# A change to a kernel

A Trainium2 kernel in raw Bass. Each change is traced through the code before it is run; then its result is given, and at the end why.

## The inputs

From the reference program:

~~~python
D_MODEL = 1024
BATCH = 1
SEQ = 256
DEPTH = 2
CHUNK = 64
Q_BLOCK = 128
NORM_EPS = 1e-6
RWKV_HEADS = 8
RWKV_HEAD_DIM = 64
RWKV_WIDTH = RWKV_HEADS * RWKV_HEAD_DIM
DECAY_LORA = 64
ICLR_LORA = 64
GATE_LORA = 128
DECAY_SCALE = math.exp(-0.5)
LNX_EPS = 64e-5
MLA_HEADS = 8
Q_LORA = 384
KV_LORA = 256
QK_NOPE = 64
QK_ROPE = 32
V_HEAD = 64
ROPE_THETA = 10000.0
D_FF = 2816
N_EXPERTS = 8
TOP_K = 2
D_FF_EXPERT = 3584
N_DENSE = (DEPTH + 1) // 2
N_MOE = DEPTH // 2
SHIFT_SIZES = (RWKV_WIDTH, RWKV_WIDTH, RWKV_WIDTH, DECAY_LORA, ICLR_LORA, GATE_LORA)
REST_SIZES = (Q_LORA, KV_LORA, QK_ROPE, D_MODEL, D_MODEL)
SHIFT_WIDTH = sum(SHIFT_SIZES)
IN_WIDTH = SHIFT_WIDTH + sum(REST_SIZES)
HEAD_DIM = 64
A_HEADS = 8
IDX_HEADS = 4
IDX_DIM = 64
TOPK_MAX = 256
B_HEADS = 4
B_VDIM = 2 * HEAD_DIM
D_A = A_HEADS * HEAD_DIM
D_B = B_HEADS * B_VDIM
FFN_HIDDEN = -(-8 * D_MODEL // (3 * 256)) * 256
EPS = 1e-6
DENSE_Q_BLOCK = 128
SPARSE_Q_BLOCK = 32
POS_OFFSET_MAX = 4096
def setup_inputs(seed=0):
    out = dict(first_inputs(seed))
    for name, value in second_inputs(seed + 1).items():
        if name != "x":
            out[name + "_2"] = value
    return out
def setup_inputs(seed=0):
    import zlib
    import numpy as np
    out = dict(_drawn_inputs(seed))
    spreads = {}
    factors = {'a0': 3.275,
     'k_k': 4.222,
     'lnx_g': 3.534,
     'lnx_b': 4.752,
     'q_norm': 7.506,
     'kv_norm': 3.501,
     'router_b': 3.096,
     'a_q_norm_2': 8.0,
     'a_k_norm_2': 8.0,
     'idx_k_norm_2': 3.684,
     'b_q_norm_2': 4.416,
     'b_k_norm_2': 4.991,
     'b_subln_2': 3.488}
    for name, (base, spread) in spreads.items():
        noise = np.random.default_rng([zlib.crc32(name.encode()), seed]).standard_normal(out[name].shape)
        drawn = base * np.exp(spread * noise) if base else spread * noise
        out[name] = __import__('jax').numpy.asarray(drawn.astype(out[name].dtype))
    for name, factor in factors.items():
        out[name] = (out[name] * factor).astype(out[name].dtype)
    return out
~~~

## The kernel

This version passes the check below. Parts that the changes do not touch are left out, as marked.

~~~python
import math
from contextlib import ExitStack
import numpy as np
import concourse.bass as bass
import concourse.mybir as mybir
F32 = mybir.dt.float32
I32 = mybir.dt.int32
ALU = mybir.AluOpType
ACT = mybir.ActivationFunctionType
AX = mybir.AxisListType
P = 128
T = 256
TT = T // P
D = 1024
KD = D // P
# ... lines 16 to 22 left out
SHIFT_M = 14
# ... lines 24 to 27 left out
FW = 256
SLOTS = 6
NB = 4
# ... lines 31 to 37 left out
STRIP = 32
# ... lines 39 to 46 left out
NSTAT, NDYN = len(STATIC), NS - len(STATIC)
LATE = NS * STRIP - 3 * STRIP
FE = 512
CHUNKS_E = FF_E // FE
WIDE = 5
# ... lines 52 to 100 left out
GATES_AT = {"B": [[0, 1], [2, 3], [4], [5, 6], [7]], "A": [[8], [9], [10], [11], [12], [13], [14], [15], []]}
# ... lines 102 to 154 left out
        self.n, self.pos, self.done, self.per = n, 0, [0] * n, 0
# ... lines 156 to 163 left out
        self.before, self.per = list(self.done), per
# ... lines 165 to 167 left out
        self.done = [b + trips * (d - b) for b, d in zip(self.before, self.done)]
def build(nc, A, out):
    ctx = ExitStack()
    with ctx:
        def sb(name, shape, dt=F32):
            return ctx.enter_context(nc.sbuf_tensor(name, shape, dt))
        def sem(name):
            return ctx.enter_context(nc.semaphore(name))
        ring = sb("ring", [P, SLOTS, 2048])
# ... lines 177 to 182 left out
        w4 = sb("w4", [P, 20 * 1024])
        sh = sb("sh", [P, SHIFT_M, T])
        qa = sb("qa", [P, 6, T])
        sg = sb("sg", [P, 16, T])
# ... lines 187 to 194 left out
        small = sb("small", [P, 128])
        pc = sb("pc", [P, RJ, NCH])
        iwt = sb("iwt", [P, TT, 4])
        up = sb("up", [P, 2, 512])
# ... lines 199 to 203 left out
        ring_loaded = [sem(f"ring_loaded{i}") for i in range(SLOTS)]
# ... lines 205 to 207 left out
        dve_step, act_step = sem("dve_step"), sem("act_step")
        silu_ready = sem("silu_ready")
# ... lines 210 to 215 stand in the diff
        wide_loaded = [sem(f"wide_loaded{i}") for i in range(WIDE)]
        wide_used = [sem(f"wide_used{i}") for i in range(WIDE)]
# ... lines 218 to 221 left out
        h_ready = sem("h_ready")
        headscaled = sem("headscaled")
        halves_swapped = sem("halves_swapped")
# ... lines 225 to 240 left out
        roped = sem("roped")
# ... lines 242 to 262 left out
        token_sums_ready, first_copied = sem("token_sums_ready"), sem("first_copied")
        ysub = sem("ysub")
        sent, heard, used_banks = {}, {}, {}
        def one(name):
            sent[name] = sent.get(name, 0) + 1
            return 1
        def counts_of(who):
            reg, steps = [None], [0]
            def count(k, per):
                return k + reg[0] * per if per else k
            def next_of(name, per=1):
                k = heard[who, name] = heard.get((who, name), 0) + per
                return k
            def read_out(key):
                b, k, per = used_banks[key]
                return drained[b], count(k + 1, per)
            def full(key):
                b, k, per = used_banks[key]
                return filled[b], count(k + 1, per)
            def stepped():
                steps[0] += 1
                return steps[0]
            return reg, count, next_of, read_out, full, stepped
        def psum_of(key):
            return area[used_banks[key][0]]
        def reader_of(key):
            return drained[used_banks[key][0]]
        W4 = w4[:, :]
        def slot4(i, n=1):
            return W4[:, i * 1024:(i + n) * 1024]
# ... lines 293 to 296 left out
        def c(name, lo=0, hi=None):
# ... lines 298 to 308 left out
        def col2(l, name, j=0, n=1):
            i = l * V2_ROWS + V2[name] + j
            return pv[:, 2, i:i + n]
# ... lines 312 to 325 left out
        Z4, T4, Loff = [chunk_heads(2), chunk_heads(15)], [chunk_heads(3), chunk_heads(14)], [chunk_heads(6), chunk_heads(1)]
# ... lines 327 to 346 left out
        FT = FF // P
        hidden = tiles(0, FT)
        hidden_sums = W4[:, FT * T:2 * FT * T]
        h_sums = W4[:, 2 * FT * T:2 * FT * T + 2048].rearrange("p (i k t) -> p i k t", i=4, t=P)
# ... lines 351 to 354 left out
        DOWN_PARTS = [(0, 4), (8, 4), (16, 3)]
        UP_UNITS, DOWN_UNITS = 2 * (FF // FW - 1), D // FW
        UNIT_PIECES = UP_UNITS + DOWN_UNITS * len(DOWN_PARTS)
        def hidden_sums_of(j):
            k0, half = DOWN_PARTS[j]
            return hidden_sums[:, k0 * T:k0 * T + 4 * half * P].rearrange("p (i k t) -> p i k t", i=4, t=P)
        def halves_of_tokens(src, half):
            lo, hi = src[:, 0:half, :], src[:, half:2 * half, :]
            return lo[:, :, 0:P], lo[:, :, P:T], hi[:, :, 0:P], hi[:, :, P:T]
        def weight_sums_of(n, half):
            return weight_sums[n % 2][:, 0:4 * half * P].rearrange("p (i k t) -> p i k t", i=4, t=P)
        def unit_of_piece(n):
            if n < UP_UNITS:
# ... lines 368 to 374 stand in the diff
        wide_at = y_at + NJ * D
        wide = [ring[:, 2 * i:2 * i + 2, :].rearrange("p a n -> p (a n)") for i in range(3)] + \
            [W4[:, wide_at + 4096 * i:wide_at + 4096 * (i + 1)] for i in range(2)]
        h_nat = sg[:, 0:8, :].rearrange("p (a k) t -> p a (k t)", a=TT)
        pick_in = sh[:, 0:6, :].rearrange("p j t -> p (j t)").rearrange("p (a s) -> p a s", a=TT)
        pick_out = sh[:, 6:12, :]
# ... lines 381 to 384 left out
        hid_e = sg[:, 0:12, :].rearrange("p (j b) t -> p j (b t)", j=NJ)
        copies = [sg[:, 12:16, :].rearrange("p (b m) t -> p b (m t)", b=2), up]
# ... lines 387 to 400 left out
        avn, bvn = (slot4(i).rearrange("p (a n) -> p a n", a=TT) for i in (10, 11))
        sq2, rs2, rtmp = sh[:, 0:4, :], sh[:, 4:8, :], sh[:, 8:12, :]
        rl = W4[:, 12 * 1024:12 * 1024 + 1536].rearrange("p (h n) -> p h n", h=4)
        sc, wk, gt, eq = (W4[:, 14 * 1024 + i * 384:14 * 1024 + (i + 1) * 384] for i in range(4))
        selm = W4[:, 14 * 1024 + 1536:14 * 1024 + 1920]
        cs_ = W4[:, 13 * 1024 + 512:13 * 1024 + 896]
        sm2, pT2 = (slot4(i)[:, 0:768].rearrange("p (b n) -> p b n", b=2) for i in (16, 17))
        pb2 = W4[:, 0:1536].rearrange("p (b n) -> p b n", b=4)
# ... lines 409 to 414 stand in the diff
        ahead, expert_of, taken, nth, keyed = (table(EXPERTS, EXPERTS) for _ in range(5))
# ... lines 416 to 423 left out
        logit_parts = sg[:, 12, :]
        router = dict(lg=lambda a: small[:, 32 + 8 * a:40 + 8 * a], m8=lambda a: small[:, 48 + 8 * a:56 + 8 * a],
# ... lines 426 to 435 left out
        def _(pe):
            reg, count, next_of, read_out, full, stepped = counts_of("pe")
            banks, beside, slots = Turns(NB), ([3], [0] * 4), Turns(SLOTS)
            release, wide_release = [], []
            def mm(o, lhsT, rhs, start=True, stop=True, last=False, skip=False):
                ins = nc.tensor.matmul(o, lhsT, rhs, start=start, stop=stop, skip_group_check=skip)
                if wide_release and not last:
                    ins.then_inc(wide_used[wide_release.pop(0)], 1)
                elif release and not last:
                    ins.then_inc(ring_used[release.pop(0)], 1)
                return ins
            def take(key):
                b, k, per = used_banks[key] = banks.next()
                if k or per:
                    pe.wait_ge(drained[b], count(k, per))
                return bank[b], filled[b]
# ... lines 452 to 478 left out
            def contract(o, kt, lhs, rhs):
                for k in range(kt):
                    ins = mm(o, lhs(k), rhs(k), k == 0, k == kt - 1, last=k == kt - 1)
                return ins
# ... lines 483 to 508 left out
            def attention(tag, q_of, k_of, v_of, rows, take_scores, beside=None, first=None):
                sm, pb, pT, oT, mask, scale, n, comps = attention_plan(tag)
                def scores(us):
                    ts = [take_scores(tag + ("s", u)) for u in us]
                    for (t, _), u in zip(ts, us):
                        mm(t[:, 0:P], q_of(u, 0), k_of(u, P), last=True)
                    for (t, f), u in zip(ts, us):
                        mm(t[:, P:3 * P], q_of(u, 1), k_of(u, T), last=True).then_inc(f, 1)
                def scores_ahead(hd):
                    if tag[0] == "B":
                        scores([2 * hd, 2 * hd + 1])
                    elif tag[0] == "mla":
                        scores([hd])
                    elif hd % 2 == 0:
                        scores([hd, hd + 1])
                scores_ahead(0)
                scores_ahead(1)
                if first:
                    first()
                if beside:
                    beside(-1)
                for hd in range(n):
                    if hd + 2 < n:
                        scores_ahead(hd + 2)
                    pe.wait_ge(probs, next_of("probs"))
                    t, f = take(tag + ("t", hd))
                    p = pb[:, hd * comps % (2 * comps), :]
                    for i in range(3):
                        ins = nc.tensor.transpose(t[:, i * P:(i + 1) * P], p[:, i * P:(i + 1) * P], ident)
                    ins.then_inc(f, 1)
                    if beside:
                        beside(hd)
                    t, f = take(tag + ("o", hd))
                    pe.wait_ge(*read_out(tag + ("t", hd)))
                    o = t[rows(hd), 0:T]
                    mm(o, v_of(hd, 0), pT[:, hd % 2, 0:T], True, False, last=True, skip=True)
                    mm(t[rows(hd), P:T], v_of(hd, 1), pT[:, hd % 2, T:T + P], False, True, last=True,
                       skip=True).then_inc(f, 1)
# ... lines 547 to 669 left out
            def fold_mods():
                t, f = take_at(("mods",), 0)
                s, uses = mod_at_slot[23]
# ... lines 673 to 687 left out
            def seven_products(key, parts_of, unit, behind=None):
                (a, full_a), (b, full_b) = take_at(key + ("a",), 2 * (unit % 4)), (None, None)
                for part, (n, half, src, sums, ready) in enumerate(parts_of):
# ... lines 691 to 695 left out
                    B11, B12, B21, B22 = halves_of_tokens(src, half)
                    W = weight_sums_of(n, half)
                    def product(o, left, right, opens, done=None):
                        for k in range(half):
                            ins = mm(o, left(k), right[:, k, :], opens and first and k == 0, final and k == half - 1,
                                     last=done is not None and k == half - 1, skip=True)
                        if done is not None:
                            ins.then_inc(done, 1)
# ... lines 704 to 727 left out
                def behind(n):
                    pass_mods(n + 2)
                    if mods and n == UNIT_PIECES - 2:
                        folded_columns()
# ... lines 732 to 901 left out
            for l in range(2):
# ... lines 903 to 925 left out
                def fold_late(i):
                    s, uses = late_at_slot[i]
# ... lines 928 to 1145 left out
                def roped_query(u, a):
                    if u == 2 and a == 0:
                        pe.wait_ge(*read_out(("kn_", l, 3)))
                    if u == 4 and a == 0:
                        pe.wait_ge(roped, next_of("roped"))
# ... lines 1151 to 1169 left out
            for l in range(2):
# ... lines 1171 to 1181 left out
                def between(u):
# ... lines 1183 to 1191 left out
                        head_sums(3)
                    elif u == 22:
# ... lines 1194 to 1207 stand in the diff
                def beside_a(hd):
                    gate_tiles("A", hd)
# ... lines 1210 to 1252 left out
                pe.wait_ge(roped, next_of("roped"))
# ... lines 1254 to 1279 left out
        def _(act):
            reg, count, next_of, read_out, full, stepped = counts_of("act")
            def fn(o, i, f, **kw):
                return nc.scalar.activation(o, i, f, **kw)
            def square_pair(p):
                fn(sq[:, 2 * p:2 * p + 2, :], x[:, 2 * p:2 * p + 2, :], ACT.Square).then_inc(x_squared, one("x_squared"))
            def root(keys, buf, n, eps=0):
                at = 0
                for key, w in keys:
                    act.wait_ge(*full(key))
                    fn(buf[:, at:at + w, :], psum_of(key)[:, 0:w * T].rearrange("p (j t) -> p j t", t=T), ACT.Sqrt,
                       scale=1.0 / n, bias=c("eps", eps, eps + 1)).then_inc(reader_of(key), 1)
                    at += w
            def logs(keys, buf, n, eps):
                at = 0
                for key, w in keys:
                    act.wait_ge(*full(key))
                    fn(buf[:, at:at + w, :], psum_of(key)[:, 0:w * T].rearrange("p (j t) -> p j t", t=T), ACT.Ln,
                       scale=1.0 / n, bias=c("eps", eps, eps + 1)).then_inc(reader_of(key), 1)
# ... lines 1299 to 1324 left out
            def scale_late(i):
                s, uses = late_at_slot[i]
                act.wait_ge(ring_loaded[s], uses * 16)
                for k in range(KD // 2, KD):
                    w = ring[:, s, k * T:(k + 1) * T]
                    ins = fn(w, w, ACT.Copy, scale=cpad[:, k, 11:12])
                ins.then_inc(late_scaled, 1)
            def shift_h(shifts):
# ... lines 1333 to 1339 stand in the diff
                        act.wait_ge(scores_max, next_of("scores_max"))
                        b, st = u % 2, 12 + 2 * (u % 2)
                        p = pb[:, u % (2 * comps), :]
                        fn(p[:, 0:P], sm[:, b, 0:P], ACT.Exp, bias=small[:, st:st + 1],
                                accum_out=small[:, st + 4:st + 5]).then_inc(act_step, 1)
                        act.wait_ge(act_step, stepped())
                        fn(p[:, P:3 * P], sm[:, b, P:3 * P], ACT.Exp, bias=small[:, st + 1:st + 2],
                                accum_out=small[:, st + 5:st + 6]).then_inc(exps, one("exps"))
                    if beside:
                        beside(hd)
                    if hd:
# ... lines 1351 to 1356 stand in the diff
                weighted_sum(tag, n - 2)
                if beside:
                    beside(n + 1)
                weighted_sum(tag, n - 1)
            def turned(tag, hd):
                sm, pb, pT, oT, mask, scale, n, comps = attention_plan(tag)
                act.wait_ge(*full(tag + ("t", hd)))
                nc.scalar.activation(pT[:, hd % 2, 0:384], psum_of(tag + ("t", hd))[:, 0:384], ACT.Copy
# ... lines 1365 to 1376 left out
            def scale_mods(first, last):
                for n in range(first, last):
                    s, uses = mod_at_slot[n]
                    act.wait_ge(ring_loaded[s], uses * 16)
# ... lines 1381 to 1384 left out
            def fast_ffn(key, squares, mods=False):
                for m in range(2):
                    act.wait_ge(*full(key + (0, m)))
                    fn(sh[:, m, :], psum_of(key + (0, m))[:, 0:T], ACT.Silu).then_inc(silu_ready, 1)
# ... lines 1389 to 1391 left out
                for n in range(UP_UNITS + DOWN_UNITS):
                    unit, to = key + ("unit", n), parts[n % 3]
# ... lines 1394 to 1401 left out
                    fn(to[:, 7, :], psum_of(unit + ("a",))[:, 0:P], ACT.Copy).then_inc(first_copied, one("first_copied"))
# ... lines 1403 to 1636 left out
            for l in range(2):
# ... lines 1638 to 1647 left out
                def between(u):
# ... lines 1649 to 1673 left out
                    elif u == 20:
                        act.wait_ge(*read_out(("tr", l, 7)))
# ... lines 1676 to 1697 stand in the diff
                nat, u = 0, 0
                for _, n, kind in B2_PIECES:
                    if kind == "gate":
                        break
                    if kind == "nat":
                        for a in range(TT):
                            act.wait_ge(*full(("nat", l, nat, a)))
                            nc.scalar.activation((avn, bvn)[nat // 2][:, a, (nat % 2) * 256:(nat % 2) * 256 + 256], psum_of(("nat", l, nat, a))[:, 0:n], ACT.Copy
# ... lines 1706 to 1709 left out
                    elif kind == "idx":
# ... lines 1711 to 1715 left out
                        for a in range(TT):
                            act.wait_ge(*full(("iw", l, a)))
                            nc.scalar.activation(iwt[:, a, :], psum_of(("iw", l, a))[:, 0:4], ACT.Copy, scale=0.5
# ... lines 1719 to 1721 left out
                    else:
                        for m in range(2):
                            act.wait_ge(*full(("tr", l, kind + m)))
                            nc.scalar.activation(qk[:, kind + m, :], psum_of(("tr", l, kind + m))[:, 0:T], ACT.Copy
                                                 ).then_inc(reader_of(("tr", l, kind + m)), 1)
                            between(u)
# ... lines 1728 to 1738 stand in the diff
            next_of("x_ready", 4)
            for g in range(2):
                for a in range(TT):
                    act.wait_ge(*full(("out", a, g)))
                    nc.scalar.activation(h[:, 2 * (2 * a + g):2 * (2 * a + g) + 2, :].rearrange("p j t -> p (j t)"), psum_of(("out", a, g))[:, 0:512], ACT.Copy
# ... lines 1744 to 1750 left out
        def _(dve):
# ... lines 1752 to 1754 left out
            def tt(o, a, b, op):
                return V.tensor_tensor(o, a, b, op)
# ... lines 1757 to 1760 left out
            MUL, ADD, SUB = ALU.mult, ALU.add, ALU.subtract
# ... lines 1762 to 1827 left out
            def attention(tag, lam=None, beside=None):
                sm, pb, pT, oT, mask, scale, n, comps = attention_plan(tag)
                def scaled(u):
                    b, st = u % 2, 12 + 2 * (u % 2)
                    dve.wait_ge(*full(tag + ("s", u)))
                    t = psum_of(tag + ("s", u))
                    stt(sm[:, b, :], t[:, 0:384], scale, mask, MUL, ADD).then_inc(reader_of(tag + ("s", u)), 1)
                    dve.wait_ge(*read_out(tag + ("s", u)))
                    V.tensor_reduce(small[:, st:st + 1], sm[:, b, 0:P], AX.X, ALU.max)
                    V.tensor_reduce(small[:, st + 1:st + 2], sm[:, b, P:3 * P], AX.X, ALU.max).then_inc(dve_step, 1)
                    dve.wait_ge(dve_step, stepped())
                    ts(small[:, st:st + 2], small[:, st:st + 2], -1.0).then_inc(scores_max, one("scores_max"))
                def normed(u):
                    st = 16 + 2 * (u % 2)
                    p = pb[:, u % (2 * comps), :]
                    dve.wait_ge(exps, next_of("exps"))
                    V.reciprocal(small[:, st + 4:st + 6], small[:, st:st + 2]).then_inc(dve_step, 1)
                    dve.wait_ge(dve_step, stepped())
                    r = small[:, st + 4:st + 6]
                    if comps == 2 and u % 2:
                        ts(r, r, lam).then_inc(dve_step, 1)
                        dve.wait_ge(dve_step, stepped())
                        p0 = pb[:, (u - 1) % (2 * comps), :]
                        stt(p0[:, 0:P], p[:, 0:P], r[:, 0:1], p0[:, 0:P], MUL, ADD)
                        stt(p0[:, P:3 * P], p[:, P:3 * P], r[:, 1:2], p0[:, P:3 * P], MUL, ADD).then_inc(probs, one("probs"))
                    else:
                        ts(p[:, 0:P], p[:, 0:P], r[:, 0:1])
                        ins = ts(p[:, P:3 * P], p[:, P:3 * P], r[:, 1:2])
                        if comps == 1:
                            ins.then_inc(probs, one("probs"))
                        else:
                            ins.then_inc(dve_step, 1)
                            dve.wait_ge(dve_step, stepped())
                scaled(0)
                for u in range(n * comps):
                    if u + 1 < n * comps:
                        scaled(u + 1)
                    normed(u)
                    if beside and u % comps == comps - 1:
                        beside(u // comps)
            def pick(s, m, k, gt_, eq_, cum_, st):
# ... lines 1869 to 1872 left out
                V.tensor_reduce(small[:, st:st + 1], gt_, AX.X, ADD).then_inc(dve_step, 1)
                dve.wait_ge(dve_step, stepped())
                ts(small[:, st:st + 1], small[:, st:st + 1], -1.0, float(k)).then_inc(dve_step, 1)
                dve.wait_ge(dve_step, stepped())
                n = s.shape[-1]
                V.tensor_tensor_scan(cum_, c("reset")[:, 1:2].to_broadcast([P, n]), eq_, 0.0, MUL, ADD).then_inc(dve_step, 1)
                dve.wait_ge(dve_step, stepped())
                ts(cum_, cum_, small[:, st:st + 1], op0=ALU.is_le).then_inc(dve_step, 1)
# ... lines 1881 to 1885 left out
            def folded_sums():
                dve.wait_ge(*full(("mod_columns",)))
                t = psum_of(("mod_columns",))
                for w, dst in enumerate((mod_next, mod_last)):
                    ins = tt(dst[:, :].rearrange("p (q m) -> p q m", m=2),
                             t[:, 24 * w:24 * w + 24].rearrange("p (m q) -> p q m", m=2),
                             col1(1, f"ada_b{w}", 0, 24).rearrange("p (q m) -> p q m", m=2), ADD)
                ins.then_inc(reader_of(("mod_columns",)), 1)
# ... lines 1894 to 1906 stand in the diff
                if i == 0:
                    dve.wait_ge(*full(("g", 0, RJ - 1)))
                dve.wait_ge(ring_loaded[s], uses * 16)
# ... lines 1910 to 1921 left out
            def add_half(n, width):
# ... lines 1923 to 1927 left out
                to = ring[:, s, 0:width] if width > 256 else mod_part[n]
# ... lines 1929 to 1934 left out
            def fast_ffn(key, add_to_x, mods=False):
                loaded = {}
                def weights(n):
# ... lines 1938 to 1941 left out
                    A11, A12 = w[:, 0:half, 0:P], w[:, half:2 * half, 0:P]
                    A21, A22 = w[:, 0:half, P:FW], w[:, half:2 * half, P:FW]
                    return A11, A12, A21, A22, weight_sums_of(n, half), ring_loaded[s], until
                def first_sum(n):
                    A11, A12, A21, A22, S, arrived, until = weights(n)
# ... lines 1947 to 1949 left out
                    tt(S[:, 0], A21, A22, ADD).then_inc(dve_step, 1)
                    loaded[n] = stepped()
                def middle_sums(n):
                    A11, A12, A21, A22, S, _, _ = weights(n)
                    tt(S[:, 2], A11, A21, SUB)
                    dve.wait_ge(dve_step, loaded[n])
                    tt(S[:, 1], S[:, 0], A11, SUB).then_inc(dve_step, 1)
                    loaded[n] = stepped()
                def last_sum(n):
                    A11, A12, A21, A22, S, _, _ = weights(n)
                    dve.wait_ge(dve_step, loaded[n])
                    tt(S[:, 3], A12, S[:, 1], SUB).then_inc(weight_sums_ready, one("weight_sums_ready"))
                def from_first_bank(u):
                    unit, to = key + ("unit", u), parts[u % 3]
                    bank_a = psum_of(unit + ("a",)).rearrange("p (i t) -> p i t", t=P)
                    dve.wait_ge(first_copied, next_of("first_copied"))
                    tt(to[:, 0:6:5, :], to[:, 7:8, :].to_broadcast([P, 2, P]), bank_a[:, 1:3, :], ADD).then_inc(dve_step, 1)
                    dve.wait_ge(dve_step, stepped())
                    tt(to[:, 4, :], to[:, 5, :], bank_a[:, 3, :], ADD).then_inc(reader_of(unit + ("a",)), 1)
                def seventh_product(u):
                    unit, to = key + ("unit", u), parts[u % 3]
                    bank_b = psum_of(unit + ("b",))
                    dve.wait_ge(*read_out(unit + ("a",)))
                    dve.wait_ge(*full(unit + ("b",)))
                    tt(to[:, 3:7:3, :], to[:, 4:6, :], bank_b[:, 0:P].unsqueeze(1).to_broadcast([P, 2, P]), ADD).then_inc(dve_step, 1)
                    loaded["seventh"] = stepped()
                def other_quarters(u):
                    unit, to = key + ("unit", u), parts[u % 3]
                    dve.wait_ge(dve_step, loaded["seventh"])
                    tt(to[:, 1:3, :], to[:, 4:7:2, :], psum_of(unit + ("b",))[:, P:3 * P].rearrange("p (i t) -> p i t", t=P),
                       ADD).then_inc(reader_of(unit + ("b",)), 1)
                def gated(u):
# ... lines 1982 to 1985 left out
                    ins = tt(hidden[:, 2 * q:2 * q + 2, :].rearrange("p j t -> p (j t)"),
                             parts[(u - 1) % 3][:, 0:4, :].rearrange("p i t -> p (i t)"),
                             parts[u % 3][:, 0:4, :].rearrange("p i t -> p (i t)"), MUL)
                    for j, (k0, half) in enumerate(DOWN_PARTS):
# ... lines 1990 to 1996 stand in the diff
                            gated(u)
# ... lines 1998 to 2004 stand in the diff
                for m in range(2):
# ... lines 2006 to 2008 left out
                    tt(hidden[:, m, :], psum_of(key + (0, m))[:, T:2 * T], sh[:, m, :], MUL).then_inc(reader_of(key + (0, m)), 1)
                before = None
                for n in range(UNIT_PIECES):
# ... lines 2012 to 2014 left out
                    if before is not None:
# ... lines 2016 to 2065 left out
            def on_picks(a, static, dyn, own, op):
                shape = [P, NSTAT // 3, 3, STRIP]
                dst = static_slots(pick_in[:, a, :]).rearrange("p j (c i) -> p j c i", i=STRIP)
# ... lines 2069 to 2073 left out
                dst = first_slots(pick_in[:, a, :])
                tt(dst, dst if own else over(c("row"), NJ), each(dyn[:, a, 0:NJ], STRIP), op)
                dst = pick_in[:, a, LATE:].rearrange("p (s i) -> p s i", i=STRIP)
# ... lines 2077 to 2188 left out
            for l in range(2):
# ... lines 2190 to 2413 left out
                if l == 0:
                    dve.wait_ge(h_ready, 2 * KD)
                    def gated_to_x(g, quarters):
                        for m in (2 * g, 2 * g + 1):
                            lo = 2 * (m % 2)
# ... lines 2419 to 2480 left out
                dve.wait_ge(x_ready, sent["x_ready"])
            for l in range(2):
                if l:
                    full_norm(("m1", l, 0), h, col2(l, "attn_norm", 0, 8), h_ready, "h_ready")
                else:
# ... lines 2486 to 2488 left out
                    for j in range(KD):
                        stt(h[:, j, :], xg[:, j, :], col2(0, "attn_norm", j), by, MUL, MUL
                            ).then_inc(h_ready, one("h_ready"))
# ... lines 2492 to 2499 left out
                    for b in range(2):
                        tt(small[:, 8 + b:9 + b], small[:, 5 + 2 * b:6 + 2 * b], small[:, 4 + 2 * b:5 + 2 * b], SUB).then_inc(dve_step, 1)
# ... lines 2502 to 2507 stand in the diff
                    dve.wait_ge(dve_step, stepped())
                    for hd in range(1, 4):
                        stt(s, rl[:, hd, lo:hi], iwt[:, a, hd:hd + 1], s, MUL, ADD).then_inc(dve_step, 1)
                        dve.wait_ge(dve_step, stepped())
                    tt(s, s, c("causal", lo, hi), ADD).then_inc(dve_step, 1)
                    dve.wait_ge(dve_step, stepped())
                    V.tensor_copy(wk[:, lo:hi], s).then_inc(dve_step, 1)
                    dve.wait_ge(dve_step, stepped())
                m8 = small[:, 48:56]
                def selection_rounds(lo, hi, first, last):
                    for r in range(first, last):
                        V.max(m8, wk[:, lo:hi]).then_inc(dve_step, 1)
                        dve.wait_ge(dve_step, stepped())
                        if r < K_SEL // 8 - 1:
                            V.match_replace(wk[:, lo:hi], m8, wk[:, lo:hi], GONE).then_inc(dve_step, 1)
# ... lines 2523 to 2525 left out
                def selection(part):
# ... lines 2527 to 2536 left out
                    elif part == 4:
                        selection_rounds(P, 3 * P, 6, 8)
                        selection_pick(P, 3 * P)
                        ts(selm, gt, -1.0, -NEG, ADD, MUL).then_inc(dve_step, 1)
# ... lines 2541 to 2543 left out
                for part, (g, n) in enumerate(HN_GROUPS):
# ... lines 2545 to 2551 left out
                    dve.wait_ge(headscaled, sent["headscaled"])
                    for i in range(0, n, 2):
                        w = min(2, n - i)
                        cos = rope[:, 2:3, :].to_broadcast([P, w, T])
                        sin = rope[:, 3:4, :].to_broadcast([P, w, T])
                        tt(qkr[:, g + i:g + i + w, :], qk[:, g + i:g + i + w, :], cos, MUL)
                        dve.wait_ge(halves_swapped, next_of("halves_swapped"))
# ... lines 2559 to 2564 left out
                    if g == 8:
                        ins.then_inc(index_roped, one("index_roped"))
# ... lines 2567 to 2573 stand in the diff
                        dve.wait_ge(dve_step, stepped())
# ... lines 2575 to 2581 stand in the diff
                        dve.wait_ge(gates_open, next_of("gates_open"))
                    dve.wait_ge(*full(("ub", l, m)))
                    t = psum_of(("ub", l, m))
                    tt(mrg2[:, m, :], t[:, 0:T], sg[:, 8 + m, :], MUL).then_inc(reader_of(("ub", l, m)), 1)
                for m in range(KD):
# ... lines 2587 to 2590 left out
                    tt(tmp2[:, m % 4, :], t[:, 0:T], sg[:, m, :], MUL).then_inc(reader_of(("ua", l, m)), 1)
# ... lines 2592 to 2601 left out
                dve.wait_ge(h_ready, sent["h_ready"])
# ... lines 2603 to 2611 left out
                dve.wait_ge(x_ready, sent["x_ready"])
        @block.sync
        def _(sp_):
            reg, count, next_of, read_out, full, stepped = counts_of("sp")
            slots, wide_until = Turns(SLOTS), {}
            def load(src, kc, n):
# ... lines 2618 to 2622 left out
                sp_.dma_start(ring[:, s, 0:kc * n].rearrange("p (c n) -> p c n", c=kc), src).then_inc(ring_loaded[s], 16)
# ... lines 2624 to 2652 left out
            for l in range(2):
# ... lines 2654 to 2677 left out
                else:
                    sp_.wait_ge(ids_ready, next_of("ids_ready"))
                    for n, (kind, i, k) in enumerate(PIECES):
# ... lines 2681 to 2690 left out
                        for r in range(EXPERTS):
# ... lines 2692 to 2697 left out
                            else:
                                to = n % WIDE
# ... lines 2700 to 2713 left out
        def _(pool):
# ... lines 2715 to 2737 left out
            for l in range(2):
                if l:
                    b, k, _ = used_banks["g", 0, 3]
                    pool.wait_ge(filled[b], k + 1)
                    pool.wait_ge(mod_summed, sent["mod_summed"])
                pool.dma_start(up[0:64, 0, :], A["w_up"][l]).then_inc(up_in, 16)
                pool.dma_start(up[64:128, 0, :], A["a_up"][l]).then_inc(up_in, 16)
                pool.dma_start(up[:, 1, :], A["g_up"][l]).then_inc(up_in, 16)
# ... lines 2746 to 2761 left out
            for l in range(2):
                for part, (g, n) in enumerate(HN_GROUPS):
                    pool.wait_ge(headscaled, len(HN_GROUPS) * l + part + 1)
                    for i in range(0, n, 2):
                        w = min(2, n - i)
# ... lines 2767 to 2772 stand in the diff
        'w_up', 'a0', 'a_up', 'g_up', 'k_k', 'k_a', 'r_k', 'lnx_g', 'lnx_b', 'rwkv_out', 'q_norm', 'w_qb', 'kv_norm',
        'w_kvb', 'mla_out', 'w_o', 'ffn_w1', 'ffn_w3', 'ffn_w2', 'router_w', 'router_b', 'moe_w1', 'moe_w3', 'moe_w2',
# ... lines 2775 to 2777 left out
def kernel(**inputs):
# ... lines 2779 to 2783 left out
    arrays, A = {}, {}
    for name in _INS + ["consts"]:
        a = constants() if name == "consts" else _np.ascontiguousarray(inputs[name])
        arrays[f"in_{name}_dram"] = a
        A[name] = nc.dram_tensor(f"in_{name}_dram", a.shape, _mybir.dt.from_np(a.dtype), kind="ExternalInput").ap()
# ... lines 2789 to 2792 left out
~~~

## The check

Each version is built for the chip and then run in the instruction-level simulator with its race detector on. The run must end, and the outputs must be finite and agree with the reference within bounds. A version can fail by a data race, a semaphore race, a deadlock, NaN or inf, wrong values, a read of memory that it has not written, or a refusal by the build. The simulator fills memory that was never written with NaN and refuses most reads of bytes that still belong to an earlier tile.

## Change 1, to the kernel above

~~~diff
--- before.py
+++ after.py
@@ -210,6 +210,8 @@
         acc_full = sem("acc_full")
         part_scaled = sem("part_scaled")
         late_scaled, late_folded = sem("late_scaled"), sem("late_folded")
+        gate_added, gate_sums_ready, gate_sums_used = sem("gate_added"), sem("gate_sums_ready"), sem("gate_sums_used")
+        gate_copied, gate_biased = sem("gate_copied"), sem("gate_biased")
         angles = sem("angles")
         selected, ids_ready, grouped, weighted = sem("selected"), sem("ids_ready"), sem("grouped"), sem("weighted")
         strips_known = sem("strips_known")
@@ -368,7 +370,7 @@
                 return n, 0, True
             unit, part = divmod(n - UP_UNITS, len(DOWN_PARTS))
             return UP_UNITS + unit, part, part == len(DOWN_PARTS) - 1
-        weights_at, mod_at_slot, late_at_slot = {}, {}, {}
+        weights_at, mod_at_slot, late_at_slot, gate_at_slot = {}, {}, {}, {}
         late_part = [up[:, i // 2, i % 2 * T:i % 2 * T + T] for i in range(4)]
         hgT = W4[:, 0:KD * SLOTS_E].rearrange("p (k s) -> p k s", k=KD)
         y_at = KD * SLOTS_E
@@ -409,6 +411,11 @@
         oA2, oB2 = tiles(18, 4), tiles(19, 4)
         mrg2, tmp2 = tiles(12, 8), tiles(14, 4)
         xg, sqg = tiles(18, 8), sg[:, 0:8, :]
+        def four(ap):
+            return [ap[:, 512 * i:512 * (i + 1)].rearrange("p (k t) -> p k t", t=P) for i in range(ap.shape[-1] // 512)]
+        gate_tokens = four(slot4(15)) + four(up.rearrange("p b n -> p (b n)"))
+        gate_weights = [four(slot4(2, 2)), four(slot4(12)) + four(slot4(13)[:, 0:512]) + four(slot4(1)[:, 512:1024])]
+        gate_parts = [ap.rearrange("p (i t) -> p i t", t=P) for ap in (slot4(4), sh[:, 8:12, :].rearrange("p j t -> p (j t)"))]
         picked, placed, unpicked = words(16), words(16), words(16)
         keys, ranks, ids, key_of, left, most, more, need = (words(8) for _ in range(8))
         upto, before, base, nth_at, nth_rank = (words(8) for _ in range(5))
@@ -1194,14 +1201,36 @@
                         head_sums(4)
                 nat, u, held = 0, 0, []
                 def gate_tiles(tag, hd):
+                    half = KD // 2
+                    B11, B12, B21, B22 = halves_of_tokens(h[:, :, :], half)
+                    T1, T2, T3, T4 = gate_tokens
+                    def product(o, left, right, opens, done=None):
+                        for k in range(half):
+                            ins = mm(o, left(k), right[:, k, :], opens and k == 0, k == half - 1,
+                                     last=done is not None and k == half - 1, skip=True)
+                        if done is not None:
+                            ins.then_inc(done, 1)
                     for m in GATES_AT[tag][hd + 1]:
+                        n = m // 2
                         if m % 2 == 0:
                             held[:] = piece(8, 256)
                         s, w = held
-                        t, f = take(("gt", l, m))
-                        lo = m % 2 * P
-                        contract(t[:, 0:T], KD, lambda k: w(k, lo, lo + P), lambda k: h[:, k, :]).then_inc(f, 1)
-                        if m % 2:
+                        S1, S2, S3, S4 = ((lambda k, i=i: gate_weights[n % 2][i][:, k, :]) for i in range(4))
+                        if m % 2 == 0:
+                            gate_at_slot[l, n] = s, slots.done[s]
+                            t, f = take(("gt", l, n, "a"))
+                            product(t[:, 0:P], lambda k: w(k, 0, P), B11, True)
+                            product(t[:, P:2 * P], lambda k: w(half + k, 0, P), B21, False)
+                            if n == 0:
+                                pe.wait_ge(token_sums_ready, next_of("token_sums_ready"))
+                            pe.wait_ge(gate_sums_ready, 8 * l + n + 1)
+                            product(t[:, 2 * P:3 * P], S2, T2, False)
+                            product(t[:, 3 * P:4 * P], S1, T1, False, f)
+                        else:
+                            t, f = take(("gt", l, n, "b"))
+                            product(t[:, 0:P], S3, T3, True)
+                            product(t[:, P:2 * P], S4, B22, False, gate_sums_used)
+                            product(t[:, 2 * P:3 * P], lambda k: w(half + k, P, FW), T4, False, f)
                             release.append(s)
                 def beside_b(hd):
                     gate_tiles("B", hd)
@@ -1333,7 +1362,7 @@
                 for j in range(KD):
                     act.wait_ge(scaled_h, next_of("scaled_h"))
                     fn(h[:, j, :], h[:, j, :], ACT.Identity, bias=shifts[:, j:j + 1]).then_inc(h_ready, one("h_ready"))
-            def attention(tag, beside=None):
+            def attention(tag, beside=None, behind=None):
                 sm, pb, pT, oT, mask, scale, n, comps = attention_plan(tag)
                 for hd in range(n):
                     for u in range(hd * comps, (hd + 1) * comps):
@@ -1351,6 +1380,8 @@
                         turned(tag, hd - 1)
                     if hd > 1:
                         weighted_sum(tag, hd - 2)
+                    if behind:
+                        behind(hd)
                 if beside:
                     beside(n)
                 turned(tag, n - 1)
@@ -1676,22 +1707,35 @@
                         head_squares(4)
                     elif u == 22:
                         head_roots(4)
-                def gate_copies(tag, hd):
-                    for m in GATES_AT[tag][hd + 1]:
-                        act.wait_ge(*full(("gt", l, m)))
-                        fn(sg[:, m, :], psum_of(("gt", l, m))[:, 0:T], ACT.Identity, bias=col2(l, "gate_bias", m)
-                           ).then_inc(reader_of(("gt", l, m)), 1)
-                def beside_b(hd):
-                    if hd != 1:
-                        gate_copies("B", hd - 2 if hd else -1)
+                def gate_biases(ms):
+                    for m in ms:
+                        if m % 2:
+                            act.wait_ge(*read_out(("gt", l, m // 2, "b")))
+                            for i in range(2):
+                                ins = fn(sg[:, m - 1 + i, :], gate_parts[m // 2 % 2][:, 2 * i:2 * i + 2, :], ACT.Identity,
+                                         bias=col2(l, "gate_bias", m - 1 + i))
+                            ins.then_inc(gate_biased, 1)
+                def gate_copies(ms):
+                    for m in ms:
+                        if m % 2 == 0:
+                            n = m // 2
+                            act.wait_ge(*full(("gt", l, n, "a")))
+                            if n > 1:
+                                act.wait_ge(gate_biased, 8 * l + n - 1)
+                            fn(gate_parts[n % 2][:, 7, :], psum_of(("gt", l, n, "a"))[:, 0:P], ACT.Copy).then_inc(gate_copied, 1)
+                def behind_b(hd):
+                    if hd:
+                        gate_biases(GATES_AT["B"][hd - 1])
+                    gate_copies(GATES_AT["B"][hd])
+                def behind_a(hd):
+                    gate_biases(GATES_AT["A"][hd - 1] if hd > 1 else GATES_AT["B"][4] if hd else GATES_AT["B"][3])
+                    gate_copies(GATES_AT["A"][hd])
                 def beside_a(hd):
-                    if hd != 1:
-                        gate_copies("A", hd - 2 if hd else -1)
                     if hd == 3:
                         root_by_log([(("yb2", l, 0), 2), (("yb2", l, 1), 2)], rs2, P, 0)
                     elif hd == 9:
-                        for m in range(12, 16):
-                            act.wait_ge(*read_out(("gt", l, m)))
+                        gate_biases(GATES_AT["A"][7])
+                        act.wait_ge(gate_biased, 8 * l + 8)
                         for q in (2, 3, 0, 1):
                             fn(sg[:, 4 * q:4 * q + 4, :], sg[:, 4 * q:4 * q + 4, :], ACT.Sigmoid
                                ).then_inc(gates_open, one("gates_open"))
@@ -1728,11 +1772,11 @@
                             u += 1
                 for n in range(4):
                     act.wait_ge(*read_out(("nat", l, 2 + n // 2, n % 2)))
-                attention(("B", l), beside_b)
+                attention(("B", l), None, behind_b)
                 act.wait_ge(*read_out(("B", l, "o", 2)))
                 act.wait_ge(*read_out(("B", l, "o", 3)))
                 fn(sq2[:, :, :], oB2[:, :, :], ACT.Square).then_inc(squared, one("squared"))
-                attention(("A", l), beside_a)
+                attention(("A", l), beside_a, behind_a)
                 projected_squares("wo2", l)
                 column_roots(("m2", l, 0), 0)
                 fast_ffn(("ffn2", l), l == 0)
@@ -1894,13 +1938,13 @@
                 dve.wait_ge(*read_out(("mod_columns",)))
             def token_sums(dst, src, half):
                 B11, B12, B21, B22 = halves_of_tokens(src, half)
-                tt(dst[:, 0], B12, B11, SUB).then_inc(dve_step, 1)
+                tt(dst[0], B12, B11, SUB).then_inc(dve_step, 1)
                 first = stepped()
-                tt(dst[:, 2], B22, B12, SUB)
+                tt(dst[2], B22, B12, SUB)
                 dve.wait_ge(dve_step, first)
-                tt(dst[:, 1], B22, dst[:, 0], SUB).then_inc(dve_step, 1)
+                tt(dst[1], B22, dst[0], SUB).then_inc(dve_step, 1)
                 dve.wait_ge(dve_step, stepped())
-                tt(dst[:, 3], B21, dst[:, 1], SUB).then_inc(token_sums_ready, one("token_sums_ready"))
+                tt(dst[3], B21, dst[1], SUB).then_inc(token_sums_ready, one("token_sums_ready"))
             def add_late(i):
                 s, uses = late_at_slot[i]
                 w = ring[:, s, :]
@@ -1990,7 +2034,7 @@
                         if 2 * q + 2 == k0 + 2 * half:
                             ins.then_inc(dve_step, 1)
                             dve.wait_ge(dve_step, stepped())
-                            token_sums(hidden_sums_of(j), hidden[:, k0:k0 + 2 * half, :], half)
+                            token_sums([hidden_sums_of(j)[:, i] for i in range(4)], hidden[:, k0:k0 + 2 * half, :], half)
                 def finished(u):
                     if u < UP_UNITS:
                         if u % 2:
@@ -1998,7 +2042,7 @@
                     else:
                         dve.wait_ge(*read_out(key + ("unit", u, "b")))
                         add_to_x(u - UP_UNITS, parts[u % 3])
-                token_sums(h_sums, h[:, :, :], KD // 2)
+                token_sums([h_sums[:, i] for i in range(4)], h[:, :, :], KD // 2)
                 first_sum(0)
                 middle_sums(0)
                 last_sum(0)
@@ -2502,6 +2546,26 @@
                         dve.wait_ge(dve_step, stepped())
                         ts(small[:, 8 + b:9 + b], small[:, 8 + b:9 + b], -LAM_INIT[b], op0=ADD).then_inc(dve_step, 1)
                         dve.wait_ge(dve_step, stepped())
+                dve.wait_ge(h_ready, sent["h_ready"])
+                token_sums(gate_tokens, h[:, :, :], KD // 2)
+                def gate_quarters(ms):
+                    for m in ms:
+                        n, to = m // 2, gate_parts[m // 2 % 2]
+                        if m % 2 == 0:
+                            bank_a = psum_of(("gt", l, n, "a")).rearrange("p (i t) -> p i t", t=P)
+                            dve.wait_ge(gate_copied, 8 * l + n + 1)
+                            tt(to[:, 0:6:5, :], to[:, 7:8, :].to_broadcast([P, 2, P]), bank_a[:, 1:3, :], ADD).then_inc(dve_step, 1)
+                            dve.wait_ge(dve_step, stepped())
+                            tt(to[:, 4, :], to[:, 5, :], bank_a[:, 3, :], ADD).then_inc(reader_of(("gt", l, n, "a")), 1)
+                        else:
+                            bank_b = psum_of(("gt", l, n, "b"))
+                            dve.wait_ge(*read_out(("gt", l, n, "a")))
+                            dve.wait_ge(*full(("gt", l, n, "b")))
+                            tt(to[:, 3:7:3, :], to[:, 4:6, :], bank_b[:, 0:P].unsqueeze(1).to_broadcast([P, 2, P]), ADD
+                               ).then_inc(dve_step, 1)
+                            dve.wait_ge(dve_step, stepped())
+                            tt(to[:, 1:3, :], to[:, 4:7:2, :], bank_b[:, P:3 * P].rearrange("p (i t) -> p i t", t=P), ADD
+                               ).then_inc(reader_of(("gt", l, n, "b")), 1)
                 def selection_scores(lo, hi, a):
                     s = sc[:, lo:hi]
                     ts(s, rl[:, 0, lo:hi], iwt[:, a, 0:1]).then_inc(dve_step, 1)
@@ -2567,7 +2631,12 @@
                     elif g == 4:
                         ins.then_inc(roped, one("roped"))
                     selection(part)
+                def beside_b(hd):
+                    gate_quarters(GATES_AT["B"][hd])
                 def beside_a(hd):
+                    if hd == 0:
+                        gate_quarters(GATES_AT["B"][4])
+                    gate_quarters(GATES_AT["A"][hd])
                     if hd == 4:
                         dve.wait_ge(rooted, next_of("rooted"))
                         ts(small[:, 10:11], col2(l, "b_subln"), 1.0 - LAM_INIT[l]).then_inc(dve_step, 1)
@@ -2575,7 +2644,7 @@
                         for j in range(4):
                             ins = stt(oB2[:, j, :], oB2[:, j, :], small[:, 10:11], rs2[:, j, :], MUL, MUL)
                         ins.then_inc(ysub, one("ysub"))
-                attention(("B", l), small[:, 8 + l:9 + l])
+                attention(("B", l), small[:, 8 + l:9 + l], beside_b)
                 attention(("A", l), None, beside_a)
                 for m in range(KD):
                     if m % 4 == 0:
@@ -2767,6 +2836,26 @@
                         for to, at in ((0, 32), (32, 0), (64, 96), (96, 64)):
                             ins = pool.tensor_copy(rtmp[to:to + 32, i:i + w, :], qk[at:at + 32, g + i:g + i + w, :])
                         ins.then_inc(halves_swapped, one("halves_swapped"))
+                pool.wait_ge(halves_swapped, sent["halves_swapped"])
+                for n in range(8):
+                    s, uses = gate_at_slot[l, n]
+                    half = KD // 2
+                    w = ring[:, s, :].rearrange("p (k n) -> p k n", n=FW)
+                    A11, A12, A21, A22 = w[:, 0:half, 0:P], w[:, half:, 0:P], w[:, 0:half, P:FW], w[:, half:, P:FW]
+                    S1, S2, S3, S4 = gate_weights[n % 2]
+                    steps = 2 * (8 * l + n)
+                    if n == 1:
+                        pool.wait_ge(roped, sent["roped"] + l - 1)
+                    if n > 1:
+                        pool.wait_ge(gate_sums_used, 8 * l + n - 1)
+                    pool.wait_ge(ring_loaded[s], 16 * uses)
+                    pool.tensor_tensor(S1, A21, A22, ALU.add).then_inc(gate_added, 1)
+                    pool.tensor_tensor(S3, A11, A21, ALU.subtract)
+                    pool.wait_ge(gate_added, steps + 1)
+                    pool.tensor_tensor(S2, S1, A11, ALU.subtract).then_inc(gate_added, 1)
+                    pool.wait_ge(gate_added, steps + 2)
+                    pool.tensor_tensor(S4, A12, S2, ALU.subtract).then_inc(gate_sums_ready, 1)
+                pool.wait_ge(gate_sums_ready, 8 * (l + 1))
         for (who, name), k in heard.items():
             assert k == sent.get(name, k), (who, name, k, sent.get(name))
 _INS = ['x', 'c', 'positions', 'ada_w', 'ada_b', 'norm_mix', 'norm_ffn', 'norm_final', 'w_in', 'tshift_mu', 'w0',
~~~

### Trace

1. The hunks, in order.
   - Five semaphores: `gate_added`, `gate_sums_ready`, `gate_sums_used`, `gate_copied`, `gate_biased`. Table `gate_at_slot`.
   - Views: `gate_tokens` on `slot4(15)` and `up`; `gate_weights` on slots 2, 3 and on 12, 13[0:512], 1[512:1024]; `gate_parts` on slot 4 and `sh[:, 8:12]`.
   - PE `gate_tiles`: seven half-size products per 256-column piece, banks "a" and "b".
   - ACT: `behind` hook, `gate_copies`, `gate_biases`, and a changed `beside_a`.
   - DVE: `token_sums` takes a list and two callers are adapted; a `token_sums(gate_tokens, ...)` call after `h_ready`; `gate_quarters` called from `beside_b` and `beside_a`.
   - Pool: weight sums for eight pieces per layer.

2. Shapes. `slot4(15)` is [P,1024], which gives two [P,4,128] views. `up` flattened gives two more. `slot4(2,2)` gives four. The second weight set is 2+1+1, also four. `gate_parts[0]` is 1024 columns, eight of 128, and `sh[:, 8:12, :]` is also 1024. All operands of the new Pool instructions are in SBUF, so the rule in the Trainium skill's "PSUM — Partial Sum Buffer" that GpSimd cannot touch PSUM is kept.

3. The algebra. The order in PE is A11·B11 at 0, A12·B21 at 1, S2·T2 at 2, S1·T1 at 3; then S3·T3, S4·B22, A22·T4. T1=B12−B11, T3=B22−B12, T2=B22−T1, T4=B21−T2. The view list is `[0]..[3]`, so T1 is `dst[0]` and T2 is `dst[1]`. PE unpacks `T1, T2, T3, T4 = gate_tokens`, the same order. The Pool's S1=A21+A22, S2=S1−A11, S3=A11−A21, S4=A12−S2 mirror `first_sum` to `last_sum`. The combination in `gate_quarters` is the one in `from_first_bank`, `seventh_product` and `other_quarters`. Nothing is wrong here.

4. Accumulation flags. In bank "a" only the first product opens, at k==0. The later ones start in columns whose bits that first matmul cleared, so they overwrite and then add. Bank "b" does the same. Matmuls complete in order, so `done` on the last one covers both.

5. Counts. `GATES_AT["B"]` holds 0..7 over five entries and "A" holds 8..15 over nine, the last empty. PE uses hd+1. DVE uses B[0..3], then B[4] and A[0..7], so all sixteen are covered. ACT copies B[0..3] and A[0..7]. The missing m is 7, odd, and copies act only on even m.
   - Biases: `behind_b` does B[0..2], then `behind_a(0)` B[3], `behind_a(1)` B[4], then A[1..6], then A[7] at hd 9. A[0]=[8] is even and no bias acts on it. n=0..7 are each biased once.
   - `gate_copied` 8l+n+1 and `gate_biased` 8l+n−1 (n=2 needs 1, n=7 needs 6) fit. For n=4, m=8 is copied in `behind_a(0)` after B[3]=[5,6], which biases n=2, giving 8l+3, the value needed.

6. Could the extra banks deadlock? PE `beside(-1)` takes "a" and "b" of n=0. DVE reads them in `beside_b(0)` after `normed(1)`, and ACT copies in `behind_b(0)` after exps 0 and 1, which need only scores 0 and 1. PE issued these scores earlier. At `beside(0)`, n=1 is taken. Pool's n=1 waits for `roped` and the slot load, and neither depends on the gates. No cycle shows.

7. Pool counters. `gate_added` before piece n is 2(8l+n), and the waits are steps+1 and steps+2. `gate_sums_used` is 8l+n−1 before n, the release of piece n−2. PE waits for `gate_sums_ready` 8l+n+1 before it reads, and releases the ring slot after "b", which follows. `sent["roped"] + l - 1` selects the layer's value when there is one per layer.

8. Do the weight sums overlap live scratch? `rl` is 12288..13823, under slot 12 and 13[0:512]. Pool waits for `roped` before n=1. `cs_` starts at 13824, just past. `pb2` is 0..1535, and slot 1[512:] starts at 1536. These fit; the order of the last `rl` read lies partly in left-out lines.

9. Do the token sums overlap live scratch? `slot4(15)` is words 15360..16383, so T1 is 15360..15871 and T2 is 15872..16383. Scratch starts at 14336:
   - `gt` (i=2) is 15104..15487;
   - `eq` (i=3) is 15488..15871;
   - `selm` is `14 * 1024 + 1536` = 15872..16255.
   
   So `gt` and `eq` cover all of T1, and `selm` covers 384 of T2's 512 words. These names are used in the same layer pass.

10. When is each written? DVE runs `token_sums(gate_tokens, ...)` before the `HN_GROUPS` loop. In that loop it calls `selection(part)`, whose part 4 runs `selection_pick(P, 3 * P)` and `ts(selm, gt, -1.0, -NEG, ADD, MUL)`. T1 and T2 are overwritten by mask data after `token_sums_ready` was signalled. Nothing recomputes them. `product(..., S2, T2, ...)` and `product(..., S1, T1, ...)` then read masks for every piece whose read follows.

11. Is PE's first read ordered against those writes? Its waits are `token_sums_ready` (before selection), `gate_sums_ready` (Pool waits for `halves_swapped` and the ring load), and the earlier `pe.wait_ge(roped, ...)`. DVE increments `roped` at g == 4 ahead of `selection(part)` in the same trip. None of these follows the `selm` write. The only other possible link is `take`, waiting for a bank drained by DVE's `scaled(0)`. Which ring the B scores use is in left-out lines; `beside` is `([3], [0] * 4)`, a second set of four next to `Turns(NB)` with NB = 4, which suggests separate score banks. Then PE reads T1 and T2 while DVE writes `gt`, `eq` and `selm`, unordered. If instead the scores share the ring, the read comes after the overwrite and the gates are finite but wrong.

12. The remaining places. `mrg2` on slots 12 and 13 is written after `gates_open`, which follows `gate_biased` 8l+8, so PE's weight reads are over. The ACT bias reads are behind DVE's `reader_of` "b" increment.

13. Weighing. The overlap of `gate_tokens[0:2]` with `gt`, `eq` and `selm` is certain on every schedule, so a pass is very unlikely. The visible waits do not put PE's reads after the selection writes, so the forecast is a data race on slot 15, with plain wrong values as the alternative.

Verdict before the run: it fails with a data race (chance of passing: 6 in 100).

### Result

The version failed with a data race.

~~~text
RaceCondition: Single-core race (core 0)
READ(w4) without proper synchronization with prior op WRITE(w4) which is DVE instruction #1631, but this READ is only synchronized with DVE instructions through #1618.
Prior Instruction I-20134 : DVE TensorTensor wait:S[dve_step]>=461 out=[dt.float32@w4_set+15872:[[20480, 128], [1, 384]]] in=[dt.float32@w4_set+15872:[[20480, 128], [1, 384]], dt.float32@con_set+1393:[[2264, 128], [1, 384]]] op=AluOpType.add  update:S[dve_step]++1
Current Instruction I-10876 :  PE Matmult wait:S[gate_sums_ready]>=1 out=[dt.float32@bank3_set+256:[[512, 128], [1, 128]]] in=[dt.float32@w4_set+15872:[[20480, 128], [1, 128]], dt.float32@w4_set+2560:[[20480, 128], [1, 128]]] start_tensor_calc=False stop_tensor_calc=False tile_size=(128, 128) tile_position=(0, 0) 
~~~

## Trying a fix

Steps 9 to 11 found this fault. The message's write is DVE #1631, I-20134, on 384 words from 15872, which is `selm`. The unordered read is PE I-10876, whose operand from 15872 is T2 beside S2 at 2560; PE is synchronized only through #1618. A repair needs storage free throughout the gates: slot 14, once selection has ended.

~~~diff
--- before.py
+++ after.py
@@ -414,5 +414,5 @@
         def four(ap):
             return [ap[:, 512 * i:512 * (i + 1)].rearrange("p (k t) -> p k t", t=P) for i in range(ap.shape[-1] // 512)]
-        gate_tokens = four(slot4(15)) + four(up.rearrange("p b n -> p (b n)"))
+        gate_tokens = four(slot4(14)) + four(up.rearrange("p b n -> p (b n)"))
         gate_weights = [four(slot4(2, 2)), four(slot4(12)) + four(slot4(13)[:, 0:512]) + four(slot4(1)[:, 512:1024])]
         gate_parts = [ap.rearrange("p (i t) -> p i t", t=P) for ap in (slot4(4), sh[:, 8:12, :].rearrange("p j t -> p (j t)"))]
@@ -2547,6 +2547,4 @@
                         ts(small[:, 8 + b:9 + b], small[:, 8 + b:9 + b], -LAM_INIT[b], op0=ADD).then_inc(dve_step, 1)
                         dve.wait_ge(dve_step, stepped())
-                dve.wait_ge(h_ready, sent["h_ready"])
-                token_sums(gate_tokens, h[:, :, :], KD // 2)
                 def gate_quarters(ms):
                     for m in ms:
@@ -2632,4 +2630,6 @@
                         ins.then_inc(roped, one("roped"))
                     selection(part)
+                dve.wait_ge(h_ready, sent["h_ready"])
+                token_sums(gate_tokens, h[:, :, :], KD // 2)
                 def beside_b(hd):
                     gate_quarters(GATES_AT["B"][hd])
~~~

Slot 14, words 14336 to 15359, holds only `sc`, `wk` and part of `gt`, dead after selection, while `selm` stays untouched from 15872. The sums now follow selection on DVE, and `token_sums_ready` orders PE behind them; `tmp2` comes after the last gate product. Counts keep their order, and the DVE loop needs nothing that PE issues after this wait. Left-out readers of `rl`, slots 2 to 4 or `up` could still reveal a hidden second race. Chance of passing: 70 in 100.

The patched version passed the check.

The pass bears out the overlap as the fault; the parts of the patch were not tested apart, and the patched version was not run on a chip. That both parts are needed follows from the word ranges: on slot 15 the later sums would overwrite `selm`, and on slot 14 the earlier sums would share words with `sc`, `wk` and `gt` while selection still uses them. The patch cures the fault and keeps all seven products. It gives up forming the token sums before selection, so PE's third product must wait until selection ends. "Holds only `sc`, `wk` and part of `gt`" also rested on left-out lines. No printed line shows another place to mend.

## Why change 1 failed

The rule is the one on unsynced concurrent access, a real hazard by the Trainium skill's architecture page. Before the change the gates read only `h` and the ring, so no selection scratch lay under their operands. A chip is harmed too: by the code, later pieces follow `pe.wait_ge(probs, ...)`, which DVE raises after selection, so they read overwritten sums on any schedule (not run).

The trace in hindsight. Steps 9 to 11 decided it, and their word ranges recount correctly. Step 11 rested on a guess from `([3], [0] * 4)` about separate score banks; the message settles its doubt, since the first read is a race. Step 10 named the `ts` write; the reported one is an add on `selm`. Step 8 left the last `rl` read to unprinted lines; the patched version keeps those weight views and passed. No second fault showed.

To carry over. When new data that must live across a phase is put in a shared scratch tensor, compute its word range and compare it with every scratch view that shares the tensor. A write on that range between the producer and the last reader destroys the data even where a wait orders it, so the two uses need separate storage or an order in which they do not interleave. Where the uses do not interleave, the producer must be ordered after the last use of the old contents, and the next write on the range after the last reader.
